# A change to a kernel

A Trainium2 kernel in raw Bass. Each change is traced through the code before it is run; then its result is given, and at the end why.

## The inputs

From the reference program:

~~~python
D_MODEL = 1024
BATCH = 1
SEQ = 256
DEPTH = 1
EPS = 1e-5
HYENA_WIDTH = D_MODEL // 2
SHORT_CONV = 3
FILTER_EMB_DIM = 17
FILTER_BANDS = (FILTER_EMB_DIM - 1) // 2
FILTER_HIDDEN = 64
DECAY_TARGET = 1e-2
FAST_DECAY_PCT = 0.3
SLOW_DECAY_PCT = 1.5
ATTN_HEADS = 4
ATTN_HEAD_DIM = 64
ATTN_V_DIM = 2 * ATTN_HEAD_DIM
ATTN_WIDTH = ATTN_HEADS * ATTN_V_DIM
Q_BLOCK = 128
N_BRANCHES = 2
IN_COLS = 3 * HYENA_WIDTH + 3 * ATTN_WIDTH + N_BRANCHES * D_MODEL
N_EXPERTS = 32
TOP_K = 4
D_EXPERT = D_MODEL
SWIGLU_LIMIT = 7.0
SWIGLU_ALPHA = 1.702
EXPERT_BLOCK = 256
kernel_name = "hybrid_hyena_diffattn_moe_adaln"
~~~

The reference program's inputs, by name, type and shape:

~~~text
x: float32 [1, 256, 1024]
c: float32 [1, 1024]
w_ada: float32 [1, 1024, 6144]
b_ada: float32 [1, 6144]
norm_mix_g: float32 [1, 1024]
w_in: float32 [1, 1024, 5120]
b_in: float32 [1, 5120]
hy_conv_w: float32 [1, 3, 1536]
hy_conv_b: float32 [1, 1536]
filt_w1: float32 [1, 17, 64]
filt_b1: float32 [1, 64]
filt_w2: float32 [1, 64, 64]
filt_b2: float32 [1, 64]
filt_w3: float32 [1, 64, 64]
filt_b3: float32 [1, 64]
filt_w4: float32 [1, 64, 1024]
filt_freq: float32 [1, 64]
hy_d_skip: float32 [1, 512]
lambda_qk: float32 [1, 4, 64]
attn_subln_g: float32 [1, 128]
w_hy_out: float32 [1, 512, 1024]
w_attn_out: float32 [1, 512, 1024]
w_mix_out: float32 [1, 1024, 1024]
norm_ffn_g: float32 [1, 1024]
w_router: float32 [1, 1024, 32]
b_router: float32 [1, 32]
w_gate_up: float32 [1, 32, 1024, 2048]
b_gate_up: float32 [1, 32, 2048]
w_down: float32 [1, 32, 1024, 1024]
b_down: float32 [1, 32, 1024]
final_norm_g: float32 [1024]
~~~

## The kernel

This version passes the check below. Parts that the changes do not touch are left out, as marked.

~~~python
import math
from contextlib import ExitStack
import concourse.bass as bass
from concourse import mybir
F32 = mybir.dt.float32
I32 = mybir.dt.int32
ALU = mybir.AluOpType
ACT = mybir.ActivationFunctionType
AX = mybir.AxisListType
P = 128
D = 1024
L = 256
TT = L // P
KD = D // P
HW = 512
CT = HW // P
HEADS = 4
E = 32
TOPK = 4
FE = 1024
SLOTS = 64
ITEMS = 48
EXTRA = ITEMS - E
EPS = 1e-5
LAM_INIT = 0.2
SLOPES = [2.0 ** (-8.0 * (h + 1) / HEADS) for h in range(HEADS)]
# ... lines 27 to 33 stand in the diff
TABW = _at
def host_tables():
# ... lines 36 to 52 left out
    tab = np.zeros((P, TABW), np.float32)
    put = lambda n, v: tab.__setitem__((slice(None), slice(TAB[n][0], TAB[n][0] + TAB[n][1])), v)
# ... lines 55 to 58 left out
    put("ones", 1.0)
# ... lines 60 to 65 stand in the diff
    c = lambda a: np.ascontiguousarray(a, np.float32)
    return {"t_small": tab, "t_dft": c(dft), "t_inv": c(inv), "t_z": c(z.T),
            "t_decay": c(np.stack([decay, back]))}
def build(nc, a, out):
    with ExitStack() as ctx:
# ... lines 71 to 75 left out
        for name, words in (
                ("ring", 24576), ("x", 2048), ("xn", 2048), ("ht", 2048), ("ur", 12 * 258), ("uc", 3072),
# ... lines 78 to 84 stand in the diff
        ps = ctx.enter_context(nc.psum_tensor("ps", [P, 8, 512], F32))
        def at(name, off=0, words=None):
            o, w = regions[name]
            words = w - off if words is None else words
            assert off + words <= w, name
            return arena[:, o + off:o + off + words]
        def tab(name):
            o, w = TAB[name]
            return at("tab", o, w)
        ident, tri, iota, ones, lane = tab("ident"), tab("tri"), tab("iota"), tab("ones"), tab("lane")
# ... lines 95 to 99 left out
        xn = at("xn").rearrange("p (t d) -> p t d", t=TT)
        gate_hy = at("xn").rearrange("p (c t) -> p c t", c=KD)
        hT = at("ht").rearrange("p (k t) -> p k t", k=KD)
# ... lines 103 to 105 left out
        merged = at("ur", 0, 2048).rearrange("p (c t) -> p c t", c=KD)
# ... lines 107 to 112 stand in the diff
        kminus = at("uc", 2048, 1024).rearrange("p (t c) -> p t c", t=TT)
# ... lines 114 to 122 left out
        sc = [at("sc", 512 * j, 512).rearrange("p (c k) -> p c k", c=2) for j in range(2)]
# ... lines 124 to 129 left out
        prm, prmT = at("prm"), at("prmT")
        cs = at("cs").rearrange("p (k r) -> p k r", k=KD)
        wr = at("lam").rearrange("p (k e) -> p k e", k=KD)
        modc = at("modc").rearrange("p (g q j) -> p g q j", g=3, q=4)
        gate1B = at("dft")
        gate2B, fgB = at("qm", 0, 1024), at("qm", 1024, 1024)
        shB, gsB = at("kt"), at("ve")
        sel_bias = at("kf", 0, 2048)
        b_down = at("inv")
        tiny_at = [0]
        def tiny(words):
            o = tiny_at[0]
            tiny_at[0] += words
            return at("tiny", o, words)
        ss, rs = tiny(2), tiny(2)
        lamcol, lam2, negm, sums, rinv, rlam = tiny(1), tiny(2), tiny(4), tiny(4), tiny(4), tiny(2)
        oss, ors, nwt = tiny(4), tiny(4), tiny(8)
# ... lines 147 to 153 stand in the diff
        gsum, gden = tiny(2), tiny(2)
        gk = tiny(8).rearrange("p (k t) -> p k t", k=TOPK)
        pk = tiny(8).rearrange("p (k t) -> p k t", k=TOPK)
        M = tiny(64).rearrange("p (t e) -> p t e", t=TT)
        G = tiny(64).rearrange("p (t e) -> p t e", t=TT)
        nov, exc, inc, tmpe = tiny(32), tiny(48), tiny(32), tiny(32)
        cntT = at("prm")
        ef = tiny(ITEMS)
        ohI = tiny(ITEMS + 2)
# ... lines 163 to 168 stand in the diff
        Sel = at("ht", 1024, 256).rearrange("p (t s) -> p t s", t=TT)
# ... lines 170 to 175 left out
        u_sb, s_sb, t_sb = at("uc", 0, 512), at("uc", 512, 512), at("uc", 1024, 512)
        mask = at("cs", 0, 128).rearrange("p (i s) -> p i s", i=2)
        fin = at("xn").rearrange("p (t d) -> p t d", t=TT)
        zT = at("sc", 0, 256)
        w1, w2, w3 = at("sc", 256, 64), at("sc", 320, 64), at("sc", 384, 64)
        hid = at("qm", 0, 256)
        ang, turns = at("kt", 0, 256), at("kt", 256, 256)
        C_C, C_BHY, C_BQ, C_BK, C_BG, C_W, C_CB, C_DS, C_SG, C_F = 0, 8, 20, 24, 28, 44, 80, 92, 96, 97
        def col(c, p0=0, p1=P):
            return prmT[p0:p1, c:c + 1]
        def sem(name):
            return ctx.enter_context(nc.semaphore(name))
        names = """tab_in x_in prm_in filt_in decay_in dft_in inv_in ada_in lam_in bv_in br_in wr_in gain_in
            gub_in bd_in fg_in gub_zero out_done
            prm_zero qm_zero pad_zero prmT_ps prmT_sb sig_c silu_c
# ... lines 191 to 199 stand in the diff
            fin_sq fin_rdy dve_step act_step dve_loop act_end pool_step""".split()
        S = {n: sem(n) for n in names}
        s_front = [sem(f"front_in{j}") for j in range(6)]
        s_gu = [sem(f"gate_up_in{k}") for k in range(KD)]
# ... lines 204 to 211 left out
        def sig(eng, ins, name, value):
# ... lines 213 to 221 stand in the diff
            if kind == "ada":
# ... lines 223 to 237 left out
        def _(sp):
            def wait_used(b):
                kind, i, j = b
                if kind == "ada":
                    sp.wait_ge(S["ada_used"], 4 * i + j + 1)
# ... lines 243 to 251 stand in the diff
                sp.dma_start(block_view(b), block_source(b)).then_inc(s_front[n % 6], 16)
            def gate_up(k, expert):
                sp.dma_start(gu_slot[k], w_gu[0, expert, k * P:(k + 1) * P, :]).then_inc(s_gu[k], 16)
# ... lines 255 to 299 left out
        def _(pool):
# ... lines 301 to 306 left out
            pool.wait_ge(S["Y_rdy"], 2)
            nc.gpsimd.memset(sel_bias, 0.0).then_inc(S["gub_zero"], 1)
            pool.wait_ge(S["gub_zero"], 1)
            pool.dma_start(sel_bias[0:E, :], a["b_gate_up"][0]).then_inc(S["gub_in"], 16)
            pool.wait_ge(S["yT_ps"], 1)
# ... lines 312 to 317 stand in the diff
            def bank(b, n=512, o=0):
                return ps[:, b, o:o + n]
            def front_in(b):
                n = where[b]
                pe.wait_ge(s_front[n % 6], 16 * (n // 6 + 1))
                return block_view(b)
            pe.wait_ge(S["tab_in"], 16)
            pe.wait_ge(S["prm_in"], 16 * 13)
            pe.transpose(bank(3, 128), prm, ident).then_inc(S["prmT_ps"], 1)
# ... lines 327 to 331 left out
            mm(ps[0:64, 6, 0:256], w3[0:64, :], hid[0:64, :], start=True, stop=True).then_inc(S["f3_ps"], 1)
# ... lines 333 to 339 left out
            for k in range(KD):
# ... lines 341 to 348 stand in the diff
                        for q in range(4):
                            last = mm(ps[32 * q:32 * q + 32, b, :], cs[:, k, :], w[:, kk, q * 512:(q + 1) * 512],
                                      start=(k == 0), stop=(k == KD - 1))
                    last.then_inc(S["ada_used"], 1)
            def ada_cols(g, b):
                for j in range(4):
                    last = pe.transpose(bank(b, 128, j * 128), adr[g][:, j * P:(j + 1) * P], ident)
# ... lines 356 to 362 stand in the diff
            def spectrum(b, f0, taps):
# ... lines 364 to 374 left out
            def unit(n):
                blk, half = n // 2, n % 2
                w = front_in(("in", blk, 0))
                if n >= 3:
                    m = n - 3
                    if m in (10, 11):
                        pe.wait_ge(S["v_sb"], m - 9)
                    else:
                        pe.wait_ge(S["u_sb"], m + 1 if m < 10 else m - 1)
                b = n % 3
                if blk == 5:
                    for k in range(KD):
                        last = mm(bank(b), hT[:, k, half * P:(half + 1) * P], w[:, k, :],
                                  start=(k == 0), stop=(k == KD - 1))
                else:
                    for c in range(2):
                        cc = 2 * half + c
                        for k in range(KD):
# ... lines 393 to 402 stand in the diff
                last.then_inc(S["vt_ps"], 1)
# ... lines 404 to 409 stand in the diff
                              start=(t == 0), stop=(t == TT - 1))
# ... lines 411 to 419 stand in the diff
                for f in range(4):
                    last = mm(bank(6 + c // 2, 256, (c % 2) * 256), Y[:, f, c * P:(c + 1) * P], inv[:, f, :],
                              start=(f == 0), stop=(f == 3))
            last.then_inc(S["yT_ps"], 1)
# ... lines 424 to 449 left out
            pe.wait_ge(S["u_sb"], 14)
            pe.wait_ge(S["ada1_sb"], 1)
            ada_cols(1, 0).then_inc(S["mc1_ps"], 1)
            pe.wait_ge(S["ada2_sb"], 2)
            ada_cols(2, 1).then_inc(S["mc2_ps"], 1)
            def spread(b, g, q):
                return mm(bank(b), ident[:, 32 * q:32 * q + 1].to_broadcast([P, P]), adr[g], start=True, stop=True)
            pe.wait_ge(S["mc1_sb"], 1)
# ... lines 458 to 463 stand in the diff
                    weights_T(j)
                    if j + 2 < 2 * HEADS:
# ... lines 466 to 471 stand in the diff
                    pe.wait_ge(S["aT_sb"], 2 * HEADS)
                else:
                    pe.wait_ge(S["oT_sb"], t)
# ... lines 475 to 534 stand in the diff
            mm(bank(6, 32, 0), ones, M[:, 0, :], start=True, stop=False)
            mm(bank(6, 32, 0), ones, M[:, 1, :], start=False, stop=True)
            for t in range(TT):
                last = mm(ps[0:32, 7, 0:128], M[:, t, :], ones, start=(t == 0), stop=(t == TT - 1))
# ... lines 539 to 548 stand in the diff
# ... lines 549 to 588 left out
            def place_weights():
# ... lines 590 to 603 stand in the diff
            gate_up(0, 0)
            pe.wait_ge(S["act_rdy"], 1)
# ... lines 606 to 612 stand in the diff
# ... lines 613 to 617 left out
            pe.wait_ge(S["tables"], 2)
# ... lines 619 to 647 left out
# ... lines 648 to 671 stand in the diff
            sig(act, A(at("cs", 0, 8), prmT[:, C_C:C_C + 8], ACT.Sigmoid), "sig_c", 1)
# ... lines 673 to 681 left out
# ... lines 682 to 696 stand in the diff
                    src = ps[:, n % 3, c * 256:(c + 1) * 256]
# ... lines 698 to 719 left out
            for j in range(2 * HEADS):
                act.wait_ge(S["negm_rdy"], j + 1)
                for c in range(2):
                    last = A(sc[j % 2][:, c, :], sc[j % 2][:, c, :], ACT.Exp, scale=0.125,
                             bias=negm[:, 2 * (j % 2) + c:2 * (j % 2) + c + 1],
                             accum_out=sums[:, 2 * (j % 2) + c:2 * (j % 2) + c + 1])
                    if c == 1:
# ... lines 727 to 761 stand in the diff
            def act_copy(i):
                act.wait_ge(S["tr_done"], i + 1)
                A(actT.rearrange("p j s -> p (j s)"), ps[:, 7, :], ACT.Copy).then_inc(S["actT_rdy"], 1)
# ... lines 765 to 769 left out
# ... lines 770 to 775 stand in the diff
            n_pairs = act.value_load(table_i[0:1, 48:49], min_val=E // 2, max_val=ITEMS // 2)
# ... lines 777 to 785 left out
            for t in range(TT):
                act.wait_ge(S["x2_rdy"], 2 * t + 2)
                A(fin[:, t, :], x[:, t, :], ACT.Square, accum_out=ss[:, t:t + 1]).then_inc(S["fin_sq"], 1)
        @block.vector
        def _(v):
            V = nc.vector
            step = Steps(v, S["dve_step"])
            def rstd(dst, src, n):
                w = dst.shape[1]
# ... lines 795 to 801 stand in the diff
            v.wait_ge(S["prmT_ps"], 1)
            sig(v, V.tensor_copy(prmT, ps[:, 3, 0:128]), "prmT_sb", 1)
            def angle(n, src):
# ... lines 805 to 808 left out
                for part in (6.28125, 0.0019350051879882812, 3.019915981956753e-07):
# ... lines 810 to 815 stand in the diff
            cb = at("on", 0, 8)
            step(V.tensor_tensor(cb, at("cs", 0, 8), prmT[:, C_C:C_C + 8], ALU.mult))
# ... lines 818 to 822 left out
            sig(v, V.tensor_reduce(lam2, lprod, AX.X, ALU.add), "lam_a", 1)
# ... lines 824 to 832 stand in the diff
            V.tensor_scalar(xn[:, 1, :], x[:, 1, :], rs[:, 1:2], None, ALU.mult).then_inc(S["xn_rdy"], 1)
# ... lines 834 to 843 left out
            def ada_rows(g, b, gains):
                v.wait_ge(S["ada_used"], 4 * g + 4)
                v.wait_ge(S["ada_in"], 16 * 12)
                sig(v, V.tensor_tensor(adr[g], ps[:, b, :], adr[g], ALU.add), f"ada{g}_sb", 1)
                if gains is not None:
                    r = slice(gains, gains + 64)
                    v.wait_ge(S["gain_in"], 16 * 4)
                    sig(v, V.scalar_tensor_tensor(adr[g][r, :], adr[g][r, :], 1.0, gain[r, :], ALU.add, ALU.mult),
                        f"ada{g}_sb", 2)
# ... lines 853 to 856 left out
            def modulated(shift, scale):
                for k in range(KD):
                    last = V.tensor_scalar(hT[:, k, :], ps[:, k // 2, (k % 2) * 256:(k % 2) * 256 + 256],
                                           scale(k), shift(k), ALU.mult, ALU.add)
                return last
# ... lines 862 to 876 left out
            sig(v, V.tensor_copy(kB[:, 1, :], ps[:, 6, :]), "kf_done", 1)
            for i in range(12):
                v.wait_ge(S["u_sb"], i // 2 + 1)
                wcol = lambda j: col(C_W + 12 * j + i)
                step(V.tensor_scalar(ucv[:, i, :], uraw[:, i, 1:257], wcol(1), col(C_CB + i), ALU.mult, ALU.add))
# ... lines 882 to 891 stand in the diff
# ... lines 892 to 896 left out
# ... lines 897 to 904 stand in the diff
                                            ps[:, 6 + c // 2, (c % 2) * 256:(c % 2) * 256 + 256], ALU.mult, ALU.add))
# ... lines 906 to 911 stand in the diff
# ... lines 912 to 957 left out
# ... lines 958 to 986 stand in the diff
# ... lines 987 to 1011 left out
            step(V.tensor_tensor(tmpe, exc[:, 0:E], tab("item")[:, 0:E], ALU.subtract))
# ... lines 1013 to 1017 left out
            step(V.tensor_tensor(wrk, wrk, wide(tab("item")[:, 0:E]), ALU.add))
            step(V.scalar_tensor_tensor(wrk2, wrk, 64.0, rank, ALU.mult, ALU.add))
# ... lines 1020 to 1055 stand in the diff
                st(V.tensor_scalar(u_sb, ps[:, 5, :], 7.0, -7.0, ALU.min, ALU.max))
# ... lines 1057 to 1059 left out
            def select(st):
                for k in range(TOPK):
                    for t in range(TT):
# ... lines 1063 to 1065 left out
                        else:
                            ins = V.scalar_tensor_tensor(Sel[:, t, :], iota, s, Sel[:, t, :], ALU.is_equal, ALU.add)
# ... lines 1068 to 1093 left out
                V.tensor_copy(Pw.rearrange("p t q -> p (t q)"), ps[:, 7, 0:256]).then_inc(S["pt_sb"], 1)
# ... lines 1095 to 1100 stand in the diff
            v.wait_ge(S["sel_rdy"], 1)
# ... lines 1102 to 1107 left out
            v.wait_ge(S["tables"], 2)
# ... lines 1109 to 1130 left out
                    sig(v, V.tensor_tensor(xs, xs, u_sb, ALU.add), "x2_rdy", 2 * t + h + 1)
# ... lines 1132 to 1150 left out
~~~

## The check

Each version is built for the chip and then run in the instruction-level simulator with its race detector on. The run must end, and the outputs must be finite and agree with the reference within bounds. A version can fail by a data race, a semaphore race, a deadlock, NaN or inf, wrong values, a read of memory that it has not written, or a refusal by the build. The simulator fills memory that was never written with NaN and refuses most reads of bytes that still belong to an earlier tile.

## Change 1, to the kernel above

~~~diff
--- before.py
+++ after.py
@@ -27,7 +27,7 @@
 TWO_PI = 2.0 * math.pi
 TAB = {}
 _at = 0
-for _name, _w in (("ident", P), ("tri", P), ("iota", P), ("ones", P), ("lane", 1), ("erev", E), ("odd", 8),
+for _name, _w in (("ident", P), ("tri", P), ("iota", P), ("ones", P), ("lane", 1), ("erev", E), ("odd", 8), ("quad", E),
                   ("item", ITEMS), ("dist", TT * L)):
     TAB[_name] = (_at, _w)
     _at += _w
@@ -60,6 +60,7 @@
     put("lane", r[:, None])
     put("erev", E - np.arange(E)[None, :])
     put("odd", 1 + 2 * np.arange(8)[None, :])
+    put("quad", (r[:, None] % E == np.arange(E)[None, :]).astype(np.float32))
     put("item", np.arange(ITEMS)[None, :])
     dist = np.abs(np.arange(L)[:, None] - np.arange(L)[None, :]).reshape(TT, P, L)
     put("dist", dist.transpose(1, 0, 2).reshape(P, TT * L))
@@ -78,7 +79,7 @@
                 ("kf", 2560), ("dft", 1024), ("inv", 1024), ("qm", 2048), ("kt", 1024), ("ve", 1024),
                 ("sc", 1024), ("ab", 512), ("at", 512), ("on", 512), ("adr", 1536),
                 ("tab", TABW), ("prm", 128), ("prmT", 128), ("lam", 256), ("bv", 512), ("br", 32),
-                ("cs", 256), ("modc", 48), ("tiny", 908)):
+                ("cs", 256), ("modc", 48), ("tiny", 886)):
             region(name, words)
         arena = ctx.enter_context(nc.sbuf_tensor("arena", [P, top[0]], F32))
         table_i = ctx.enter_context(nc.sbuf_tensor("table_i", [1, 64], I32))
@@ -107,6 +108,7 @@
         ucv = at("uc").rearrange("p (c t) -> p c t", c=12)
         x0T, x1T, vT = ucv[:, 0:4], ucv[:, 4:8], ucv[:, 8:12]
         y_hyT, y_atT = x0T, x1T
+        gate_at = [ucv[:, 8 + i, :] if i < 4 else at("ur", 2048 + 256 * (i - 4), 256) for i in range(KD)]
         w4 = at("ur", 0, 1024)
         kplus = at("ur", 1024, 1024).rearrange("p (t c) -> p t c", t=TT)
         kback = at("on")
@@ -147,7 +149,6 @@
         log = tiny(64).rearrange("p (t e) -> p t e", t=TT)
         oh = tiny(256).rearrange("p (k t e) -> p k t e", k=TOPK, t=TT)
         wrk = tiny(64).rearrange("p (t e) -> p t e", t=TT)
-        wrk2 = tiny(64).rearrange("p (t e) -> p t e", t=TT)
         topv = tiny(8).rearrange("p (k t) -> p k t", k=TOPK)
         km = tiny(2)
         gexp = tiny(8).rearrange("p (k t) -> p k t", k=TOPK)
@@ -163,6 +164,8 @@
         pairs_f = tiny(2)
         cmpI = at("ab").rearrange("p (i e) -> p i e", i=EXTRA)
         pos_k = at("sc", 0, 256).rearrange("p (k t e) -> p k t e", k=TOPK, t=TT)
+        part = at("sc", 512, 256)
+        wrk2 = at("sc", 768, 64).rearrange("p (t e) -> p t e", t=TT)
         cntT2 = at("sc", 256, 128)
         GT = at("at", 0, 256)
         hTp = at("ht", 0, 1024).rearrange("p (k s) -> p k s", k=KD)
@@ -191,9 +194,9 @@
             f1_ps f2_ps f3_ps f4_ps ang_1 ang_2 ang_3 hid_1 hid_2 hid_3 filt_sb
             x_sq xn_rdy xT_ps ada_used ada0_sb ada1_sb ada2_sb mc0_ps mc1_ps mc2_ps
             mc0_sb mc1_sb mc2_sb h1_sb kA_ps kN_ps kB0_ps kB1_ps kA_sb kN_sb kB0_sb kf_done
-            u_ps u_sb v_sb vT_rdy vt_ps vt_sb V_ps Y_rdy yT_ps yhy_rdy lam_a lam_e lam_rdy
+            u_ps u_sb v_sb vT_rdy vt_ps vt_sb V_ps Y_rdy yT_ps yhy_rdy lam_a lam_e
             s_ps s_sb negm_rdy exp_done a_rdy aT_ps aT_sb o_ps o_sq on_rdy oT_ps oT_sb
-            g1_ps g1_sb pj_ps pj_sb mix_ps x1_rdy x2_rdy x1_sq xn2_rdy x2T_ps bc_ps bc_sb h2T_sb log_ps log_rdy
+            g1_ps g1_sb pj_ps pj_sb gat_rdy mix_ps x1_rdy x2_rdy x1_sq xn2_rdy x2T_ps bc_ps bc_sb h2T_sb part_ps part_sb log_ps
             top_rdy top_exp m_rdy rank_ps cnt_sb nov_rdy ex_ps g_all gt_ps gt_sb tables h2_rdy
             gu_used dn_used tr_done sc_done ga_done pt_done
             g_rdy sig_rdy act_rdy actT_rdy y_rdy ga_sb pt_sb sel_rdy wt_rdy mask_rdy
@@ -213,9 +216,10 @@
             ins.then_inc(S[name], 1)
             eng.wait_ge(S[name], value)
         w_ada, w_in = a["w_ada"], a["w_in"]
-        blocks = [("ada", 0, j) for j in range(4)] + [("in", j, 0) for j in range(8)] \
-            + [("ada", 1, j) for j in range(4)] + [("ada", 2, j) for j in range(4)] \
-            + [("in", 8, 0), ("in", 9, 0), ("hy", 0, 0), ("att", 0, 0), ("mix", 0, 0), ("mix", 1, 0)]
+        blocks = [("ada", 0, j) for j in range(4)]
+        for j in range(6):
+            blocks += [("in", j, 0)] + ([("ada", 1, j)] if j < 4 else [("ada", 2, 2 * j - 8), ("ada", 2, 2 * j - 7)])
+        blocks += [("in", j, 0) for j in range(6, 10)] + [("hy", 0, 0), ("att", 0, 0), ("mix", 0, 0), ("mix", 1, 0)]
         where = {b: n for n, b in enumerate(blocks)}
         def block_source(b):
             kind, i, j = b
@@ -243,9 +247,25 @@
                 elif kind == "in":
                     sp.wait_ge(S["u_ps"], 2 * i + 2)
                 elif kind == "mix":
-                    sp.wait_ge(S["mix_ps"], i + 1)
+                    sp.wait_ge(S["mix_ps"], i + 2)
                 else:
                     sp.wait_ge(S["pj_ps"], KD)
+            sp.dma_start(at("tab"), a["t_small"]).then_inc(S["tab_in"], 16)
+            sp.wait_ge(S["prm_zero"], 1)
+            rows = lambda v: v.rearrange("(r n) -> r n", n=P)
+            pieces = [(C_C, 8, rows(a["c"][0])), (C_BHY, 20, rows(a["b_in"][0, 0:2560])),
+                      (C_BG, 16, rows(a["b_in"][0, 3072:5120])),
+                      (C_W, 12, rows(a["hy_conv_w"][0, 0])), (C_W + 12, 12, rows(a["hy_conv_w"][0, 1])),
+                      (C_W + 24, 12, rows(a["hy_conv_w"][0, 2])), (C_CB, 12, rows(a["hy_conv_b"][0])),
+                      (C_DS, 4, rows(a["hy_d_skip"][0])), (C_SG, 1, a["attn_subln_g"])]
+            for r0, n, src in pieces:
+                sp.dma_start(prm[r0:r0 + n, :], src).then_inc(S["prm_in"], 16)
+            for r, name in ((C_F, "filt_b1"), (C_F + 1, "filt_b2"), (C_F + 2, "filt_b3"), (C_F + 3, "filt_freq")):
+                sp.dma_start(prm[r:r + 1, 0:64], a[name]).then_inc(S["prm_in"], 16)
+            for dst, name in ((zT[0:17, :], a["t_z"]), (w1[0:17, :], a["filt_w1"][0]), (w2[0:64, :], a["filt_w2"][0]),
+                              (w3[0:64, :], a["filt_w3"][0]), (w4[0:64, :], a["filt_w4"][0])):
+                sp.dma_start(dst, name).then_inc(S["filt_in"], 16)
+            sp.dma_start(x, a["x"][0].rearrange("(t p) d -> p t d", p=P)).then_inc(S["x_in"], 16)
             for n, b in enumerate(blocks):
                 if n >= 6:
                     wait_used(blocks[n - 6])
@@ -312,6 +332,12 @@
             pool.dma_start(b_down[0:E, :], a["b_down"][0]).then_inc(S["bd_in"], 16)
             pool.wait_ge(S["s_ps"], 8)
             pool.dma_start(fgB, a["final_norm_g"][:].partition_broadcast(P)).then_inc(S["fg_in"], 16)
+            pool.wait_ge(S["bc_sb"], 4)
+            for t in range(TT):
+                pool.wait_ge(S["x2T_ps"], t + 1)
+                nc.gpsimd.tensor_tensor(xn[:, t, :], xn[:, t, :], gsB, ALU.mult).then_inc(S["pool_step"], 1)
+                pool.wait_ge(S["pool_step"], t + 1)
+                nc.gpsimd.tensor_tensor(xn[:, t, :], xn[:, t, :], shB, ALU.add).then_inc(S["h2_rdy"], 1)
         @block.tensor
         def _(pe):
             mm = pe.matmul
@@ -341,8 +367,8 @@
                 for t in range(TT):
                     last = pe.transpose(bank(k // 2, 128, (k % 2) * 256 + t * 128), xn[:, t, k * P:(k + 1) * P], ident)
             last.then_inc(S["xT_ps"], 1)
-            def ada(g, b):
-                for j in range(4):
+            def ada(g, b, js):
+                for j in js:
                     w = front_in(("ada", g, j))
                     for kk in range(2):
                         k = 2 * j + kk
@@ -356,7 +382,7 @@
                 return last
             pe.wait_ge(S["silu_c"], 1)
             pe.wait_ge(S["filt_sb"], TT)
-            ada(0, 4)
+            ada(0, 4, range(4))
             pe.wait_ge(S["ada0_sb"], 2)
             ada_cols(0, 5).then_inc(S["mc0_ps"], 1)
             pe.wait_ge(S["dft_in"], 16)
@@ -393,10 +419,15 @@
                             last = mm(bank(b, 256, c * 256), w[:, k, cc * P:(cc + 1) * P], hT[:, k, :],
                                       start=(k == 0), stop=(k == KD - 1))
                 last.then_inc(S["u_ps"], 1)
-            for n in range(12):
-                unit(n)
+            pe.wait_ge(S["kf_done"], 1)
+            for blk in range(6):
+                unit(2 * blk)
+                unit(2 * blk + 1)
+                if blk < 4:
+                    ada(1, 6, (blk,))
+                else:
+                    ada(2, 7, (2 * blk - 8, 2 * blk - 7))
             pe.wait_ge(S["vT_rdy"], 1)
-            pe.wait_ge(S["kf_done"], 1)
             for t in range(TT):
                 for c in range(CT):
                     last = pe.transpose(bank(3 + t, 128, c * 128), vT[:, c, t * P:(t + 1) * P], ident)
@@ -404,6 +435,8 @@
             unit(12)
             pe.wait_ge(S["vt_sb"], 2)
             unit(13)
+            pe.wait_ge(S["ada1_sb"], 1)
+            pe.wait_ge(S["ada2_sb"], 1)
             for f in range(4):
                 for t in range(TT):
                     last = mm(bank(4 + f), dft[:, t, f * P:(f + 1) * P], vtc[:, t, :],
@@ -411,9 +444,6 @@
                 last.then_inc(S["V_ps"], 1)
             unit(14)
             unit(15)
-            pe.wait_ge(S["u_sb"], 13)
-            ada(1, 1)
-            ada(2, 2)
             pe.wait_ge(S["Y_rdy"], 2)
             pe.wait_ge(S["inv_in"], 16)
             for c in range(CT):
@@ -458,6 +488,23 @@
             spread(0, 1, 0).then_inc(S["g1_ps"], 1)
             pe.wait_ge(S["mc2_sb"], 1)
             spread(2, 1, 1).then_inc(S["g1_ps"], 1)
+            def attention_gate(i):
+                m = i // 2
+                if i % 2 == 0:
+                    if m == 0:
+                        pe.wait_ge(S["g1_sb"], 1)
+                    elif m == 2:
+                        pe.wait_ge(S["g1_sb"], 2)
+                    elif m == 3:
+                        pe.wait_ge(S["u_sb"], 15)
+                w = front_in(("in", 8 + m // 2, 0))
+                cc = i % 4
+                for k in range(KD):
+                    last = mm(bank(m % 3, 256, (i % 2) * 256), w[:, k, cc * P:(cc + 1) * P], hT[:, k, :],
+                              start=(k == 0), stop=(k == KD - 1))
+                if i % 2:
+                    last.then_inc(S["u_ps"], 1)
+            attention_gate(0)
             pe.wait_ge(S["yhy_rdy"], 1)
             for j in range(2 * HEADS + 1):
                 if j < 2 * HEADS:
@@ -466,6 +513,8 @@
                         scores(j + 2)
                 if j >= 1:
                     values(j - 1)
+                if j + 1 < KD:
+                    attention_gate(j + 1)
             for t in range(TT):
                 pe.wait_ge(S["on_rdy"], t + 1)
                 if t == 0:
@@ -475,60 +524,50 @@
                 for h in range(HEADS):
                     last = pe.transpose(bank(3, 128, h * 128), on[:, h * P:(h + 1) * P], ident)
                 last.then_inc(S["oT_ps"], 1)
-            def gate_at(m):
-                n = 16 + m
-                w = front_in(("in", n // 2, 0))
-                if m >= 2:
-                    pe.wait_ge(S["pj_sb"], 2 * (m - 2) + 2)
-                for c in range(2):
-                    cc = 2 * (n % 2) + c
-                    for k in range(KD):
-                        last = mm(bank(m % 2, 256, c * 256), w[:, k, cc * P:(cc + 1) * P], hT[:, k, :],
-                                  start=(k == 0), stop=(k == KD - 1))
-                last.then_inc(S["u_ps"], 1)
-            pe.wait_ge(S["g1_sb"], 2)
-            gate_at(0)
             why, wat = front_in(("hy", 0, 0)), front_in(("att", 0, 0))
             pe.wait_ge(S["oT_sb"], TT)
-            for m in range(4):
-                if m < 3:
-                    gate_at(m + 1)
-                for i in (2 * m, 2 * m + 1):
-                    if i >= 2:
-                        pe.wait_ge(S["pj_sb"], i - 1)
-                    for src, w, o in ((y_hyT, why, 0), (y_atT, wat, 256)):
-                        for k in range(CT):
-                            last = mm(bank(4 + i % 2, 256, o), w[:, k, i * P:(i + 1) * P], src[:, k, :],
-                                      start=(k == 0), stop=(k == CT - 1))
-                    last.then_inc(S["pj_ps"], 1)
+            for i in range(KD):
+                if i >= 2:
+                    pe.wait_ge(S["pj_sb"], i - 1)
+                for src, w, o in ((y_hyT, why, 0), (y_atT, wat, 256)):
+                    for k in range(CT):
+                        last = mm(bank(4 + i % 2, 256, o), w[:, k, i * P:(i + 1) * P], src[:, k, :],
+                                  start=(k == 0), stop=(k == CT - 1))
+                last.then_inc(S["pj_ps"], 1)
             pe.wait_ge(S["pj_sb"], KD)
-            for i in range(2):
-                w = front_in(("mix", i, 0))
-                for kk in range(4):
-                    k = 4 * i + kk
-                    for t in range(TT):
+            pe.wait_ge(S["u_sb"], 18)
+            for t in range(TT):
+                for i in range(2):
+                    w = front_in(("mix", i, 0))
+                    for kk in range(4):
+                        k = 4 * i + kk
                         for h in range(2):
                             last = mm(bank(2 * t + h), merged[:, k, t * P:(t + 1) * P], w[:, kk, h * 512:(h + 1) * 512],
                                       start=(k == 0), stop=(k == KD - 1))
-                last.then_inc(S["mix_ps"], 1)
+                    if (t, i) != (0, 0):
+                        last.then_inc(S["mix_ps"], 1)
+            pe.wait_ge(S["x1_rdy"], 2)
             for i, (g, q) in enumerate(((1, 2), (1, 3), (2, 0), (2, 1), (2, 2), (2, 3))):
-                if i >= 3:
-                    pe.wait_ge(S["bc_sb"], i - 2)
-                spread(5 + i % 3, g, q).then_inc(S["bc_ps"], 1)
-            pe.wait_ge(S["xn2_rdy"], 1)
-            for k in range(KD):
-                for t in range(TT):
-                    last = pe.transpose(bank(k // 2, 128, (k % 2) * 256 + t * 128), xn[:, t, k * P:(k + 1) * P], ident)
-            last.then_inc(S["x2T_ps"], 1)
-            pe.wait_ge(S["h2T_sb"], 1)
+                if i >= 2:
+                    pe.wait_ge(S["bc_sb"], i - 1)
+                spread(i % 2, g, q).then_inc(S["bc_ps"], 1)
+            for t in range(TT):
+                pe.wait_ge(S["xn2_rdy"], t + 1)
+                for k in range(KD):
+                    last = pe.transpose(bank(4 + 2 * t + k // 4, 128, (k % 4) * 128), xn[:, t, k * P:(k + 1) * P], ident)
+                last.then_inc(S["x2T_ps"], 1)
+            pe.wait_ge(S["h2T_sb"], TT)
             pe.wait_ge(S["wr_in"], 16)
-            for t in range(TT):
-                for k in range(KD):
-                    last = mm(bank(4, 32, 32 * t), hT[:, k, t * P:(t + 1) * P], wr[:, k, :],
-                              start=(k == 0), stop=(k == KD - 1))
+            for kk in range(2):
+                for q in range(4):
+                    last = mm(ps[32 * q:32 * q + 32, 2, 0:256], wr[:, 2 * q + kk, :], hT[:, 2 * q + kk, :],
+                              start=(kk == 0), stop=(kk == 1))
+            last.then_inc(S["part_ps"], 1)
+            pe.wait_ge(S["part_sb"], 1)
+            for t in range(TT):
+                last = mm(bank(3, 32, 32 * t), part[:, t * P:(t + 1) * P], tab("quad"), start=True, stop=True)
             last.then_inc(S["log_ps"], 1)
             pe.wait_ge(S["m_rdy"], 1)
-            pe.wait_ge(S["bc_sb"], 6)
             mm(bank(5, 32, 0), tri, M[:, 0, :], start=True, stop=True)
             mm(bank(5, 32, 32), ones, M[:, 0, :], start=True, stop=False)
             mm(bank(5, 32, 32), tri, M[:, 1, :], start=False, stop=True)
@@ -539,10 +578,6 @@
             last.then_inc(S["rank_ps"], 1)
             pe.wait_ge(S["cnt_sb"], 2)
             mm(bank(4, 48, 0), cntT2[0:E, :], tri[0:E, 0:48], start=True, stop=True).then_inc(S["ex_ps"], 1)
-            pe.wait_ge(S["g_all"], TOPK)
-            for t in range(TT):
-                last = pe.transpose(ps[0:32, 7, 128 + 128 * t:256 + 128 * t], G[:, t, :], ident)
-            last.then_inc(S["gt_ps"], 1)
             def gather(p):
                 pe.wait_ge(S["sel_rdy"], p + 1)
                 for half in range(2):
@@ -590,14 +625,8 @@
                 for t in range(TT):
                     last = pe.transpose(bank(7, 128, t * 128), Wt[:, t, :], ident)
                 last.then_inc(S["pt_done"], 1)
-            pe.wait_ge(S["gt_sb"], 1)
-            pe.wait_ge(S["bd_in"], 16)
             pe.wait_ge(S["gub_in"], 16)
             pe.wait_ge(S["h2_rdy"], TT)
-            for t in range(TT):
-                for h in range(2):
-                    mm(bank(2 * t + h), GT[0:E, t * P:(t + 1) * P], b_down[0:E, h * 512:(h + 1) * 512],
-                       start=True, stop=False, skip_group_check=True)
             gather(0)
             pe.wait_ge(S["mask_rdy"], 1)
             pe.wait_ge(S["ga_sb"], 2)
@@ -606,7 +635,18 @@
             act_transpose()
             gate_up(1, 1)
             pe.wait_ge(S["actT_rdy"], 1)
+            pe.wait_ge(S["g_all"], TOPK)
+            for t in range(TT):
+                last = pe.transpose(ps[0:32, 7, 128 * t:128 + 128 * t], G[:, t, :], ident)
+            last.then_inc(S["gt_ps"], 1)
             down(0)
+            pe.wait_ge(S["gt_sb"], 1)
+            pe.wait_ge(S["bd_in"], 16)
+            pe.wait_ge(S["bc_sb"], 6)
+            for t in range(TT):
+                for h in range(2):
+                    mm(bank(2 * t + h), GT[0:E, t * P:(t + 1) * P], b_down[0:E, h * 512:(h + 1) * 512],
+                       start=True, stop=False, skip_group_check=True)
             pe.wait_ge(S["act_rdy"], 2)
             act_transpose()
             pe.wait_ge(S["actT_rdy"], 2)
@@ -648,24 +688,8 @@
         def _(act):
             A = nc.scalar.activation
             step = Steps(act, S["act_step"])
-            act.dma_start(at("tab"), a["t_small"]).then_inc(S["tab_in"], 16)
-            act.wait_ge(S["prm_zero"], 1)
-            rows = lambda v: v.rearrange("(r n) -> r n", n=P)
-            pieces = [(C_C, 8, rows(a["c"][0])), (C_BHY, 20, rows(a["b_in"][0, 0:2560])),
-                      (C_BG, 16, rows(a["b_in"][0, 3072:5120])),
-                      (C_W, 12, rows(a["hy_conv_w"][0, 0])), (C_W + 12, 12, rows(a["hy_conv_w"][0, 1])),
-                      (C_W + 24, 12, rows(a["hy_conv_w"][0, 2])), (C_CB, 12, rows(a["hy_conv_b"][0])),
-                      (C_DS, 4, rows(a["hy_d_skip"][0])), (C_SG, 1, a["attn_subln_g"])]
-            for r0, n, src in pieces:
-                act.dma_start(prm[r0:r0 + n, :], src).then_inc(S["prm_in"], 16)
-            for r, name in ((C_F, "filt_b1"), (C_F + 1, "filt_b2"), (C_F + 2, "filt_b3"), (C_F + 3, "filt_freq")):
-                act.dma_start(prm[r:r + 1, 0:64], a[name]).then_inc(S["prm_in"], 16)
             act.dma_start(at("lam"), a["lambda_qk"][0].rearrange("a b -> (a b)").partition_broadcast(P))\
                 .then_inc(S["lam_in"], 16)
-            for dst, name in ((zT[0:17, :], a["t_z"]), (w1[0:17, :], a["filt_w1"][0]), (w2[0:64, :], a["filt_w2"][0]),
-                              (w3[0:64, :], a["filt_w3"][0]), (w4[0:64, :], a["filt_w4"][0])):
-                act.dma_start(dst, name).then_inc(S["filt_in"], 16)
-            act.dma_start(x, a["x"][0].rearrange("(t p) d -> p t d", p=P)).then_inc(S["x_in"], 16)
             act.dma_start(decay, a["t_decay"].rearrange("s (t p) c -> p s t c", p=P)).then_inc(S["decay_in"], 16)
             act.dma_start(dft, a["t_dft"].rearrange("(t p) f -> p t f", p=P)).then_inc(S["dft_in"], 16)
             act.wait_ge(S["prmT_sb"], 1)
@@ -682,15 +706,15 @@
             act.dma_start(at("bv"), a["b_in"][0, 2560:3072].partition_broadcast(P)).then_inc(S["bv_in"], 16)
             act.dma_start(at("br"), a["b_router"][0].partition_broadcast(P)).then_inc(S["br_in"], 16)
             act.dma_start(inv, a["t_inv"].rearrange("(f p) t -> p f t", p=P)).then_inc(S["inv_in"], 16)
-            act.wait_ge(S["lam_a"], 1)
-            sig(act, A(lam2, lam2, ACT.Exp), "lam_e", 1)
-            act.dma_start(wr, a["w_router"][0].rearrange("(k p) e -> p k e", p=P)).then_inc(S["wr_in"], 16)
             act.wait_ge(S["x_in"], 16)
             for t in range(TT):
                 A(xn[:, t, :], x[:, t, :], ACT.Square, accum_out=ss[:, t:t + 1]).then_inc(S["x_sq"], 1)
             for n in range(1, 4):
                 act.wait_ge(S[f"ang_{n}"], 1)
                 A(hid[0:64, :], ang[0:64, :], ACT.Sin).then_inc(S[f"hid_{n}"], 1)
+            act.wait_ge(S["lam_a"], 1)
+            sig(act, A(lam2, lam2, ACT.Exp), "lam_e", 1)
+            act.dma_start(wr, a["w_router"][0].rearrange("(k p) e -> p k e", p=P)).then_inc(S["wr_in"], 16)
             def evacuate(n):
                 act.wait_ge(S["u_ps"], n + 1)
                 for c in range(2):
@@ -727,35 +751,37 @@
                         last.then_inc(S["exp_done"], 1)
                     else:
                         step(last)
-                if j == 1:
+                if j == 0:
                     for h in range(2):
                         act.wait_ge(S["g1_ps"], h + 1)
                         A(gate1B[:, 512 * h:512 * (h + 1)], ps[:, 2 * h, :], ACT.Copy).then_inc(S["g1_sb"], 1)
+                if j % 2:
+                    m = j // 2
+                    act.wait_ge(S["u_ps"], 17 + m)
+                    for c in range(2):
+                        last = A(gate_at[2 * m + c], ps[:, m % 3, c * 256:(c + 1) * 256], ACT.Identity,
+                                 bias=col(C_BG + 8 + 2 * m + c))
+                    last.then_inc(S["u_sb"], 1)
                 if j in (4, 7):
                     t = j // 4 - (j == 4)
                     act.wait_ge(S["o_ps"], 4 if j == 4 else 8)
                     if t:
                         act.wait_ge(S["on_rdy"], t)
                     A(at("bv"), ps[:, 6 + t, :], ACT.Square).then_inc(S["o_sq"], 1)
-            for m in range(4):
-                act.wait_ge(S["u_ps"], 17 + m)
-                if m >= 2:
-                    act.wait_ge(S["pj_sb"], 2 * (m - 2) + 2)
-                for c in range(2):
-                    last = A(sc[m % 2][:, c, :], ps[:, m % 2, c * 256:(c + 1) * 256], ACT.Sigmoid,
-                             bias=col(C_BG + 8 + 2 * m + c))
-                last.then_inc(S["u_sb"], 1)
+            for n, g in enumerate((at("uc", 2048, 1024), at("ur", 2048, 1024))):
+                act.wait_ge(S["u_sb"], 16 + 2 * n)
+                A(g, g, ACT.Sigmoid).then_inc(S["gat_rdy"], 1)
+            act.wait_ge(S["x1_rdy"], 2)
+            A(xn[:, 0, :], x[:, 0, :], ACT.Square, accum_out=ss[:, 0:1]).then_inc(S["x1_sq"], 1)
             for i, dst in enumerate((shB[:, 0:512], shB[:, 512:1024], gsB[:, 0:512], gsB[:, 512:1024],
                                      gate2B[:, 0:512], gate2B[:, 512:1024])):
+                if i == 3:
+                    act.wait_ge(S["x1_rdy"], 4)
+                    A(xn[:, 1, :], x[:, 1, :], ACT.Square, accum_out=ss[:, 1:2]).then_inc(S["x1_sq"], 1)
                 act.wait_ge(S["bc_ps"], i + 1)
-                A(dst, ps[:, 5 + i % 3, :], ACT.Copy).then_inc(S["bc_sb"], 1)
-            act.wait_ge(S["x1_rdy"], 2 * TT)
-            for t in range(TT):
-                A(xn[:, t, :], x[:, t, :], ACT.Square, accum_out=ss[:, t:t + 1]).then_inc(S["x1_sq"], 1)
+                A(dst, ps[:, i % 2, :], ACT.Copy).then_inc(S["bc_sb"], 1)
             act.wait_ge(S["top_rdy"], 1)
             A(gexp, gexp, ACT.Exp).then_inc(S["top_exp"], 1)
-            act.wait_ge(S["gt_ps"], 1)
-            A(GT[0:E, :], ps[0:E, 7, 128:384], ACT.Copy).then_inc(S["gt_sb"], 1)
             def sigmoid(i):
                 act.wait_ge(S["g_rdy"], i + 1)
                 A(s_sb, g_sb, ACT.Sigmoid, scale=1.702).then_inc(S["sig_rdy"], 1)
@@ -770,6 +796,8 @@
             sigmoid(0)
             act_copy(0)
             sigmoid(1)
+            act.wait_ge(S["gt_ps"], 1)
+            A(GT[0:E, :], ps[0:E, 7, 0:256], ACT.Copy).then_inc(S["gt_sb"], 1)
             y_copy(0, 0)
             act_copy(1)
             act.wait_ge(S["tables"], 2)
@@ -795,7 +823,7 @@
                 m, t = nwt[:, 0:w], nwt[:, 4:4 + w]
                 step(V.tensor_scalar(m, src, 1.0 / n, EPS, ALU.mult, ALU.add))
                 step(V.tensor_scalar(dst.bitcast(I32), m.bitcast(I32), -0.5, float(0x5F3759DF), ALU.mult, ALU.add))
-                for _ in range(4):
+                for _ in range(3):
                     step(V.scalar_tensor_tensor(t, dst, -0.5, dst, ALU.mult, ALU.mult))
                     step(V.tensor_tensor(t, t, m, ALU.mult))
                     step(V.scalar_tensor_tensor(dst, t, 1.5, dst, ALU.add, ALU.mult))
@@ -810,6 +838,9 @@
                     step(V.scalar_tensor_tensor(ang[0:64, :], turns[0:64, :], -part, ang[0:64, :], ALU.mult, ALU.add))
                 pi = 3.1415925
                 V.tensor_scalar(ang[0:64, :], ang[0:64, :], pi, -pi, ALU.min, ALU.max).then_inc(S[f"ang_{n}"], 1)
+            v.wait_ge(S["tab_in"], 16)
+            step(V.tensor_copy(ef[:, 0:E], tab("item")[:, 0:E]))
+            step(V.tensor_scalar(ohI[:, 0:E], ef[:, 0:E], lane, None, ALU.is_equal))
             v.wait_ge(S["f1_ps"], 1)
             angle(1, ps[0:64, 4, 0:256])
             v.wait_ge(S["sig_c"], 1)
@@ -824,9 +855,6 @@
             v.wait_ge(S["hid_1"], 1)
             v.wait_ge(S["f2_ps"], 1)
             angle(2, ps[0:64, 5, 0:256])
-            v.wait_ge(S["lam_e"], 1)
-            step(V.tensor_tensor(lamcol, lam2[:, 1:2], lam2[:, 0:1], ALU.subtract))
-            sig(v, V.tensor_scalar(lamcol, lamcol, -LAM_INIT, None, ALU.add), "lam_rdy", 1)
             v.wait_ge(S["x_sq"], TT)
             rstd(rs, ss, D)
             step(V.tensor_scalar(xn[:, 0, :], x[:, 0, :], rs[:, 0:1], None, ALU.mult))
@@ -882,10 +910,12 @@
                 step(V.scalar_tensor_tensor(ucv[:, i, :], uraw[:, i, 0:256], wcol(0), ucv[:, i, :], ALU.mult, ALU.add))
                 step(V.scalar_tensor_tensor(ucv[:, i, :], uraw[:, i, 2:258], wcol(2), ucv[:, i, :], ALU.mult, ALU.add))
             sig(v, V.tensor_tensor(vT, vT, x1T, ALU.mult), "vT_rdy", 1)
+            ada_rows(1, 6, None)
             v.wait_ge(S["bv_in"], 16)
             for t in range(TT):
                 v.wait_ge(S["u_ps"], 11 + t)
                 V.tensor_tensor(ve[:, t, :], ps[:, (10 + t) % 3, :], at("bv"), ALU.add).then_inc(S["v_sb"], 1)
+            ada_rows(2, 7, 0)
             v.wait_ge(S["V_ps"], 4)
             t0, t1 = flat
             for f in range(2):
@@ -897,8 +927,6 @@
                 step(V.tensor_tensor(t0, vr, kB[:, f, :], ALU.mult))
                 step(V.tensor_tensor(t1, vs, a2, ALU.mult))
                 sig(v, V.tensor_tensor(Y[:, 2 + f, :], t0, t1, ALU.add), "Y_rdy", f + 1)
-            ada_rows(1, 1, None)
-            ada_rows(2, 2, 0)
             v.wait_ge(S["yT_ps"], 1)
             for c in range(CT):
                 step(V.scalar_tensor_tensor(vT[:, c, :], vT[:, c, :], col(C_DS + c),
@@ -906,6 +934,9 @@
             sig(v, V.tensor_tensor(y_hyT, x0T, vT, ALU.mult), "yhy_rdy", 1)
             ada_columns(1, 0)
             ada_columns(2, 1)
+            v.wait_ge(S["lam_e"], 1)
+            step(V.tensor_tensor(lamcol, lam2[:, 1:2], lam2[:, 0:1], ALU.subtract))
+            step(V.tensor_scalar(lamcol, lamcol, -LAM_INIT, None, ALU.add))
             def logits(j):
                 t, h = j // HEADS, j % HEADS
                 s = sc[j % 2]
@@ -958,29 +989,34 @@
             head_turned(1)
             mt = at("ab")
             for i in range(KD):
-                m = i // 2
                 v.wait_ge(S["pj_ps"], i + 1)
-                v.wait_ge(S["u_sb"], 15 + m)
+                v.wait_ge(S["gat_rdy"], i // 4 + 1)
                 b = ps[:, 4 + i % 2, :]
                 step(V.tensor_tensor(mt[:, 0:256], b[:, 0:256], gate_hy[:, i, :], ALU.mult))
-                step(V.tensor_tensor(mt[:, 256:512], b[:, 256:512], sc[m % 2][:, i % 2, :], ALU.mult))
+                step(V.tensor_tensor(mt[:, 256:512], b[:, 256:512], gate_at[i], ALU.mult))
                 sig(v, V.tensor_tensor(merged[:, i, :], mt[:, 0:256], mt[:, 256:512], ALU.add), "pj_sb", i + 1)
-            v.wait_ge(S["mix_ps"], 2)
             v.wait_ge(S["g1_sb"], 2)
             for t in range(TT):
+                v.wait_ge(S["mix_ps"], 2 * t + 1)
                 for h in range(2):
                     step(V.tensor_tensor(flat[0], ps[:, 2 * t + h, :], gate1B[:, 512 * h:512 * (h + 1)], ALU.mult))
                     xs = x[:, t, 512 * h:512 * (h + 1)]
                     sig(v, V.tensor_tensor(xs, xs, flat[0], ALU.add), "x1_rdy", 2 * t + h + 1)
-            v.wait_ge(S["x1_sq"], TT)
-            rstd(rs, ss, D)
-            step(V.tensor_scalar(xn[:, 0, :], x[:, 0, :], rs[:, 0:1], None, ALU.mult))
-            sig(v, V.tensor_scalar(xn[:, 1, :], x[:, 1, :], rs[:, 1:2], None, ALU.mult), "xn2_rdy", 1)
-            v.wait_ge(S["x2T_ps"], 1)
-            modulated(lambda k: mc(1, 8 + k), lambda k: mc(2, k)).then_inc(S["h2T_sb"], 1)
+                v.wait_ge(S["x1_sq"], t + 1)
+                rstd(rs[:, t:t + 1], ss[:, t:t + 1], D)
+                sig(v, V.tensor_scalar(xn[:, t, :], x[:, t, :], rs[:, t:t + 1], None, ALU.mult), "xn2_rdy", t + 1)
+            for t in range(TT):
+                v.wait_ge(S["x2T_ps"], t + 1)
+                for k in range(KD):
+                    o = (k % 4) * 128
+                    last = V.tensor_scalar(hT[:, k, t * P:(t + 1) * P], ps[:, 4 + 2 * t + k // 4, o:o + 128],
+                                           mc(2, k), mc(1, 8 + k), ALU.mult, ALU.add)
+                last.then_inc(S["h2T_sb"], 1)
+            v.wait_ge(S["part_ps"], 1)
+            V.tensor_copy(part, ps[:, 2, 0:256]).then_inc(S["part_sb"], 1)
             v.wait_ge(S["log_ps"], 1)
             v.wait_ge(S["br_in"], 16)
-            step(V.tensor_tensor(log, ps[:, 4, 0:64].rearrange("p (t e) -> p t e", t=TT),
+            step(V.tensor_tensor(log, ps[:, 3, 0:64].rearrange("p (t e) -> p t e", t=TT),
                                  at("br").unsqueeze(1).to_broadcast([P, TT, E]), ALU.add))
             erev = tab("erev").unsqueeze(1).to_broadcast([P, TT, E])
             for k in range(TOPK):
@@ -1020,36 +1056,6 @@
             for k in range(TOPK):
                 step(V.tensor_tensor(pos_k[:, k, :, :], oh[:, k, :, :], wrk2, ALU.mult))
             step(V.tensor_reduce(pk, pos_k, AX.X, ALU.add))
-            v.wait_ge(S["top_exp"], 1)
-            step(V.tensor_tensor(gsum, gexp[:, 0, :], gexp[:, 1, :], ALU.add))
-            step(V.tensor_tensor(gsum, gsum, gexp[:, 2, :], ALU.add))
-            step(V.tensor_tensor(gsum, gsum, gexp[:, 3, :], ALU.add))
-            step(V.reciprocal(gden, gsum))
-            step(V.tensor_tensor(gk, gexp, gden.unsqueeze(1).to_broadcast([P, TOPK, TT]), ALU.mult))
-            for k in range(TOPK):
-                g2 = gk[:, k, :].unsqueeze(2).to_broadcast([P, TT, E])
-                if k == 0:
-                    sig(v, V.tensor_tensor(G, oh[:, 0, :, :], g2, ALU.mult), "g_all", 1)
-                else:
-                    step(V.tensor_tensor(wrk, oh[:, k, :, :], g2, ALU.mult))
-                    sig(v, V.tensor_tensor(G, G, wrk, ALU.add), "g_all", k + 1)
-            step(V.tensor_tensor(cmpI, inc.unsqueeze(1).to_broadcast([P, EXTRA, E]),
-                                 tab("item")[:, 0:EXTRA].unsqueeze(2).to_broadcast([P, EXTRA, E]), ALU.is_le))
-            step(V.tensor_copy(ef[:, 0:E], tab("item")[:, 0:E]))
-            step(V.tensor_reduce(ef[:, E:ITEMS], cmpI, AX.X, ALU.add))
-            step(V.tensor_scalar(ef[:, E:ITEMS], ef[:, E:ITEMS], float(E - 1), None, ALU.min))
-            step(V.memset(ohI[:, ITEMS:ITEMS + 2], 0.0))
-            step(V.tensor_scalar(ohI[:, 0:ITEMS], ef, lane, None, ALU.is_equal))
-            step(V.tensor_scalar(tmpe[:, 0:8], tab("odd"), exc[:, 40:41], None, ALU.is_le))
-            step(V.tensor_reduce(pairs_f[:, 0:1], tmpe[:, 0:8], AX.X, ALU.add))
-            step(V.tensor_scalar(pairs_f[:, 0:1], pairs_f[:, 0:1], float(E // 2), None, ALU.add))
-            sig(v, V.tensor_copy(table_i[0:1, 0:ITEMS], ef[0:1, :]), "tables", 1)
-            step(V.tensor_scalar(pairs_f[:, 1:2], pairs_f[:, 0:1], -1.0, None, ALU.add))
-            sig(v, V.tensor_copy(table_i[0:1, 48:50], pairs_f[0:1, 0:2]), "tables", 2)
-            v.wait_ge(S["bc_sb"], 6)
-            for t in range(TT):
-                step(V.tensor_tensor(xn[:, t, :], xn[:, t, :], gsB, ALU.mult))
-                sig(v, V.tensor_tensor(xn[:, t, :], xn[:, t, :], shB, ALU.add), "h2_rdy", t + 1)
             def activate(i, st):
                 v.wait_ge(S["gu_used"], i * 8 + 8)
                 sig(v, V.tensor_scalar(g_sb, ps[:, 4, :], 7.0, None, ALU.min), "g_rdy", i + 1)
@@ -1095,6 +1101,31 @@
             select(step)
             rows_of(0)
             gathered(0)
+            v.wait_ge(S["top_exp"], 1)
+            step(V.tensor_tensor(gsum, gexp[:, 0, :], gexp[:, 1, :], ALU.add))
+            step(V.tensor_tensor(gsum, gsum, gexp[:, 2, :], ALU.add))
+            step(V.tensor_tensor(gsum, gsum, gexp[:, 3, :], ALU.add))
+            step(V.reciprocal(gden, gsum))
+            step(V.tensor_tensor(gk, gexp, gden.unsqueeze(1).to_broadcast([P, TOPK, TT]), ALU.mult))
+            for k in range(TOPK):
+                g2 = gk[:, k, :].unsqueeze(2).to_broadcast([P, TT, E])
+                if k == 0:
+                    sig(v, V.tensor_tensor(G, oh[:, 0, :, :], g2, ALU.mult), "g_all", 1)
+                else:
+                    step(V.tensor_tensor(wrk, oh[:, k, :, :], g2, ALU.mult))
+                    sig(v, V.tensor_tensor(G, G, wrk, ALU.add), "g_all", k + 1)
+            step(V.tensor_tensor(cmpI, inc.unsqueeze(1).to_broadcast([P, EXTRA, E]),
+                                 tab("item")[:, 0:EXTRA].unsqueeze(2).to_broadcast([P, EXTRA, E]), ALU.is_le))
+            step(V.tensor_reduce(ef[:, E:ITEMS], cmpI, AX.X, ALU.add))
+            step(V.tensor_scalar(ef[:, E:ITEMS], ef[:, E:ITEMS], float(E - 1), None, ALU.min))
+            step(V.memset(ohI[:, ITEMS:ITEMS + 2], 0.0))
+            step(V.tensor_scalar(ohI[:, E:ITEMS], ef[:, E:ITEMS], lane, None, ALU.is_equal))
+            step(V.tensor_scalar(tmpe[:, 0:8], tab("odd"), exc[:, 40:41], None, ALU.is_le))
+            step(V.tensor_reduce(pairs_f[:, 0:1], tmpe[:, 0:8], AX.X, ALU.add))
+            step(V.tensor_scalar(pairs_f[:, 0:1], pairs_f[:, 0:1], float(E // 2), None, ALU.add))
+            sig(v, V.tensor_copy(table_i[0:1, 0:ITEMS], ef[0:1, :]), "tables", 1)
+            step(V.tensor_scalar(pairs_f[:, 1:2], pairs_f[:, 0:1], -1.0, None, ALU.add))
+            sig(v, V.tensor_copy(table_i[0:1, 48:50], pairs_f[0:1, 0:2]), "tables", 2)
             activate(0, step)
             weigh(step)
             advance(step)
~~~

### Trace

1. Hunks in order.
 - Table gains `quad` (32 words); `tiny` goes 908 to 886; `gate_at` becomes eight views in `uc` 2048..3072 and `ur` 2048..3072.
 - `wrk2` moves to `sc` 768..832; `part` is `sc` 512..768.
 - Names: `lam_rdy`, `log_rdy` leave; `gat_rdy`, `part_ps`, `part_sb` enter.
 - `blocks` interleaves ada with in; mix use counts become `i + 2`; startup DMAs move from ACT to SP.
 - Pool forms the second modulation. PE runs ada(1) in bank 6 and ada(2) in bank 7 between units, the attention gates inside attention, mix by token tile, the router in two stages, and GT plus bias after `down(0)`.
 - ACT: gate evacuation at odd j, sigmoid in place, Square per tile. DVE: three Newton steps, per-tile norm, late gates and tables.

2. Space. Words: ring 24576, x/xn/ht 6144, ur 3096, uc 3072, kf 2560, dft and inv 2048, qm 2048, kt and ve 2048, sc 1024, ab/at/on 1536, adr 1536, tab 1145, prm and prmT 256, lam 256, bv 512, br 32, cs 256, modc 48, tiny 886. That is 53079 words, 212316 bytes; `table_i` adds 256, giving 212572. The Trainium skill's SBUF page leaves about 208 KiB, 212992 bytes. It fits by a few hundred bytes. Printed `tiny` calls after the removal total 831; the old printed total was 895 of 908, so at most 13 hidden words remain, 844 of 886.

3. Ring order. Blocks: ada0 at 0..3, in0 4, ada1.0 5, in1 6, ada1.1 7, in2 8, ada1.2 9, in3 10, ada1.3 11, in4 12, ada2.0 and ada2.1 13, 14, in5 15, ada2.2 and ada2.3 16, 17, in6..in9 18..21, hy 22, att 23, mix 24, 25. PE consumes in that order. `ada_used` still counts in group order, so `4 * i + j + 1` holds. Block 20 waits for 14, `ada_used` 10; block 24 waits for in6, `u_ps` 14. None waits for a later block.

4. Banks 6 and 7 for ada. Could a spectrum copy still be reading bank 6? `pe.wait_ge(S["kf_done"], 1)` now stands before unit 0, and `kf_done` marks the copy out of bank 6. The DVE copies before it are left out, so their order is not judged. Each ada group starts at k = 0 in its own 32-partition quadrant. V rewrites both banks only after `ada1_sb` 1 and `ada2_sb` 1, signalled by the DVE adds that read them.

5. Does V's new wait make a cycle? DVE goes `vT_rdy`, `ada_rows(1, 6, None)`, two `v_sb`, `ada_rows(2, 7, 0)`, then `V_ps`. PE has issued all twelve ada blocks before waiting for `vT_rdy`. Unit 13 needs `v_sb` 1, which DVE gives before ada_rows(2); unit 14 follows V. `gain_in` was needed for PE's early `ada0_sb` 2, assuming that unseen call passes gains; no circle appears in print. The removed `u_sb` 13 wait guarded banks 1 and 2; `u_sb` 14 stands before `ada_cols(1, 0)`.

6. Attention gates. `attention_gate(0)` waits `g1_sb` 1, which ACT gives at j = 0 after `negm_rdy` 1. The loop only issues scores(j + 2), so scores 0 and 1 are issued in left-out lines before it; `g1_ps` 1 and 2 are also issued before. Trips: i = 1 comes in PE's j = 0, giving `u_ps` 17 for ACT j = 1; i = 3 in PE j = 2, 18 for ACT j = 3; i = 7 in PE j = 6, 20 for ACT j = 7. Of ACT's work, each needs only what comes earlier. ACT j = 4 needs `o_ps` 4, from values(3) in PE j = 4, after exponential 4.

7. Gate banks 0, 1, 2, 0. Bank 0 is freed by `g1_sb` 1, bank 1 by `mc2_sb`, bank 2 by `g1_sb` 2, bank 0 again by `u_sb` 15. The start of the second half clears bits, not data, and the first half has finished. Banks that hidden scores use cannot be read off.

8. Gate storage. vT is last read by DVE before `yhy_rdy`, and `negm_rdy` follows on DVE, so ACT's write at j = 1 is ordered. `ur` 2048..3072 held uraw, consumed before `vT_rdy`, and then vtc, which V reads before `V_ps` 4, and `negm_rdy` follows DVE's wait for that; `merged` stops at 2048. `u_sb` was 14; m = 0..3 makes 15..18, so ACT's waits 16 and 18 cover the halves, and DVE waits `gat_rdy` 1 for i = 0..3, 2 for the rest.

9. Mix. Increments skip (0,0): (0,1) gives 1, (1,0) gives 2, (1,1) gives 3. DVE waits 1, then 3; slot release waits 2 and 3. Banks 0..2 are free after `u_sb` 18, bank 3 after `oT_sb`.

10. Norm circle? DVE x1 tile 0, `x1_rdy` 2; ACT squares, `x1_sq` 1, copies bc 0..2; PE's spreads 0..2 need only `bc_sb` 1. ACT i = 3 waits `x1_rdy` 4, which needs `mix_ps` 3 (already issued) and `x1_sq` 1. Spread 5 waits `bc_sb` 4, after that. It runs through. Squares overwrite `gate_hy` only after all pj.

11. Transposes t = 0 use banks 4, 5 (free by `pj_sb` 8), t = 1 banks 6, 7 (o read before `on_rdy`). Pool waits `bc_sb` 4 for shB and gsB and `x2T_ps` t + 1 before overwriting xn; its two instructions are separated by `pool_step`. All operands are SBUF. Earlier use of `pool_step` is not printed.

12. Router. Quadrant q sums k = 2q and 2q + 1 into bank 2, and `quad` folds partition p into expert p mod 32, so all eight k enter once. Bank 2 and 3 were last read before `xn2_rdy` 2. `part` is copied only after `part_ps`; `sc` 512..768 is clear of pos_k, cntT2 and wrk2. Scale `mc(2, k)` and shift `mc(1, 8 + k)` keep their places.

13. GT and bias. Is bank 7 free? `actT_rdy` 1 precedes the G transposes, and `gt_sb` 1 precedes the next act_transpose. ACT reaches GT after sigmoid(1), fed by gate_up(1, 1), issued earlier on PE. Banks 0, 1 are covered by `bc_sb` 6; 2, 3 by `part_sb` and by `m_rdy` behind the DVE log read. Gather and `down(0)` formerly ran after the opened bias groups, which implies that they leave 0..3 alone. What else lives in `at` and `ab` then is left out.

14. Late tables. `ohI` 0..31 and `ef` 0..31 are written early after `tab_in`; items 0 and 1 use those columns only. `gk` is set before `weigh(step)`, and `tables` before the waits of 2. wrk is overwritten after wrk2 and pk are done.

15. Startup and numbers. SP keeps the `prm_zero` wait. The wr DMA still follows `lam_a`, and `lamcol` follows `lam_e` on DVE before logits. Three Newton steps from a seed off by about 3% reach fp32 rounding.

16. Weighing: no printed line gives a fault. The riskiest new access is ada(2) in bank 7 ahead of V, closed by `pe.wait_ge(S["ada2_sb"], 1)`. Residual doubt lies in hidden aliases of `at`, `ab` and hidden attention banks. The forecast is a pass.

Verdict before the run: it passes the check (chance of passing: 77 in 100).

### Result

The version passed the check.

## Why change 1 passed

A near version failed with a data race:

~~~text
PsumBankConflict: PSUM bank conflict (core 0): DVE READ(ps) and the earlier PE WRITE(ps) both use PSUM bank 4, partitions 0-31, and nothing orders them: the earlier instruction is PE instruction #648 and engine DVE is only synchronized with PE instructions through #646.
Prior Instruction I-1282 :  PE Matmult out=[dt.float32@ps_set+2432:[[4096, 128], [1, 128]]] in=[dt.float32@arena_set+49688:[[53079, 128], [1, 128]], dt.float32@arena_set+27776:[[53079, 128], [1, 128]]] start_tensor_calc=True stop_tensor_calc=True is_transpose=True tile_size=(128, 128) tile_position=(0, 0) 
[cut]
~~~

From that version to this one:

~~~diff
--- before.py
+++ after.py
@@ -555,5 +555,5 @@
                 pe.wait_ge(S["xn2_rdy"], t + 1)
                 for k in range(KD):
-                    last = pe.transpose(bank(4 + k // 2, 128, (k % 2) * 256 + t * 128), xn[:, t, k * P:(k + 1) * P], ident)
+                    last = pe.transpose(bank(4 + 2 * t + k // 4, 128, (k % 4) * 128), xn[:, t, k * P:(k + 1) * P], ident)
                 last.then_inc(S["x2T_ps"], 1)
             pe.wait_ge(S["h2T_sb"], TT)
@@ -1009,6 +1009,6 @@
                 v.wait_ge(S["x2T_ps"], t + 1)
                 for k in range(KD):
-                    o = (k % 2) * 256 + t * 128
-                    last = V.tensor_scalar(hT[:, k, t * P:(t + 1) * P], ps[:, 4 + k // 2, o:o + 128],
+                    o = (k % 4) * 128
+                    last = V.tensor_scalar(hT[:, k, t * P:(t + 1) * P], ps[:, 4 + 2 * t + k // 4, o:o + 128],
                                            mc(2, k), mc(1, 8 + k), ALU.mult, ALU.add)
                 last.then_inc(S["h2T_sb"], 1)
~~~

The fragile place is the router transpose, now signalled once per token tile. DVE passes `v.wait_ge(S["x2T_ps"], t + 1)` for t = 0 and reads PSUM while PE may already be transposing t = 1, because `xn2_rdy` 2 is given before DVE starts those reads. No wait separates the two, so they must use different banks. `bank(4 + 2 * t + k // 4, 128, (k % 4) * 128)` does that: t = 0 fills banks 4 and 5, t = 1 fills 6 and 7, and DVE's read uses the same index.

The near version used `bank(4 + k // 2, 128, (k % 2) * 256 + t * 128)`, so both tiles shared every bank from 4 to 7. Its message names the PE transpose to `ps` offset 2432, which is 4 * 512 + 384: k = 1, t = 1. The input offset 27776 is the matching slice of `xn`. DVE was synchronized only through #646 and the write is #648. The DVE instruction is not printed; it is likely one of the t = 0 reads of bank 4.

The deciding rule is in the message and in the Trainium skill's PSUM page: a TensorE write and a VectorE read of one bank and quadrant collide even at disjoint columns. Before the change, one `x2T_ps` increment followed both tiles' transposes.

On a chip. No chip run of this version is shown, and a pass in the simulator leaves that open.

The trace in hindsight. The forecast was right. Step 11 decided it only in part: it places t = 0 in banks 4, 5 and t = 1 in banks 6, 7, but tests only earlier users of those banks. It never asks whether DVE may read t = 0 while PE writes t = 1, and the last step names ada(2) in bank 7 as the riskiest access instead. No step that bears on the verdict is false, but step 1 is wrong to place GT after `down(0)`: the G transposes stand before `down(0)` on PE, and only the bias matmuls follow it. The space sum in step 2 recounts to 53079 words, the row length in the message. Steps 4, 5, 6, 7 and 13 leaned on left-out lines; the pass settles, in the simulator, the doubts about hidden aliases of `at` and `ab` and about the attention banks.

To carry over. When one completion signal is split into one per tile so that DVE can read a tile early, check that the next tile's TensorE writes go to other PSUM banks or quadrants, or wait until DVE has read, since disjoint columns of one bank and quadrant still collide when nothing orders the two.
